# A change to a kernel

A Trainium2 kernel in Tile. Each change is traced through the code before it is run; then its result is given, and at the end why.

## The inputs

From the reference program:

~~~python
D_MODEL = 1024
BATCH = 1
SEQ = 2048
DEPTH = 1
DEC_BATCH = 1
DEC_SEQ = 2048
PAST_LEN = 128
HEAD_DIM = 64
N_HEADS = 8
N_KV_HEADS = 2
Q_PER_KV = N_HEADS // N_KV_HEADS
ATTN_WIDTH = N_HEADS * HEAD_DIM
KV_WIDTH = N_KV_HEADS * HEAD_DIM
N_FGROUPS = 8
FGROUP_DIM = 64
F_WIDTH = N_FGROUPS * FGROUP_DIM
MIX_WIDTH = ATTN_WIDTH + F_WIDTH
IN_WIDTH = ATTN_WIDTH + 2 * KV_WIDTH + ATTN_WIDTH + F_WIDTH + F_WIDTH
PLE_DIM = 256
GRID_W = 64
Q_BLOCK = 128
ROPE_THETA = 10000.0
EPS = 1e-6
kernel_name = "hybrid_gqa_fnet_encoder"
_drawn_inputs = setup_inputs
def setup_inputs(seed: int = 0) -> dict:
    key = jax.random.key(seed)
    ks = jax.random.split(key, 16)
    f32 = jnp.float32
    nrm = lambda k, shape, s: jax.random.normal(k, shape, f32) * s
    return {
        "x_prompt": nrm(ks[0], (BATCH, SEQ, D_MODEL), 1.0),
        "x_sample": nrm(ks[1], (DEC_BATCH, DEC_SEQ, D_MODEL), 1.0),
        "p_prompt": nrm(ks[2], (DEPTH, BATCH, SEQ, PLE_DIM), 1.0),
        "p_sample": nrm(ks[3], (DEPTH, DEC_BATCH, DEC_SEQ, PLE_DIM), 1.0),
        "g_norm": 1.0 + nrm(ks[4], (DEPTH, D_MODEL), 0.02),
        "w_in": nrm(ks[5], (DEPTH, D_MODEL, IN_WIDTH), D_MODEL ** -0.5),
        "g_q": 1.0 + nrm(ks[6], (DEPTH, HEAD_DIM), 0.02),
        "g_k": 1.0 + nrm(ks[7], (DEPTH, HEAD_DIM), 0.02),
        "w_fmix": nrm(ks[8], (DEPTH, N_FGROUPS, FGROUP_DIM, FGROUP_DIM), FGROUP_DIM ** -0.5),
        "w_out": nrm(ks[9], (DEPTH, MIX_WIDTH, D_MODEL), MIX_WIDTH ** -0.5),
        "g_ple": 1.0 + nrm(ks[10], (DEPTH, D_MODEL), 0.02),
        "w_ple_gate": nrm(ks[11], (DEPTH, D_MODEL, D_MODEL), D_MODEL ** -0.5),
        "w_ple": nrm(ks[12], (DEPTH, PLE_DIM, D_MODEL), PLE_DIM ** -0.5),
        "g_final": 1.0 + nrm(ks[13], (D_MODEL,), 0.02),
    }
def setup_inputs(seed=0):
    import zlib
    import numpy as np
    out = dict(_drawn_inputs(seed))
    spreads = {}
    factors = {'g_norm': 7.738,
     'g_q': 8.0,
     'g_k': 8.0,
     'g_ple': 64.0,
     'g_final': 7.503,
     'p_prompt': 2.987,
     'p_sample': 2.979,
     'w_ple_gate': 4.461,
     'w_ple': 2.982}
    for name, (base, spread) in spreads.items():
        noise = np.random.default_rng([zlib.crc32(name.encode()), seed]).standard_normal(out[name].shape)
        drawn = base * np.exp(spread * noise) if base else spread * noise
        out[name] = __import__('jax').numpy.asarray(drawn.astype(out[name].dtype))
    for name, factor in factors.items():
        out[name] = (out[name] * factor).astype(out[name].dtype)
    return out
~~~

## The kernel

This version passes the check below. Parts that the changes do not touch are left out, as marked.

~~~python
import math
from contextlib import ExitStack
import numpy as np
import concourse.bass as bass
import concourse.tile as tile
import concourse.bass_isa as bass_isa
from concourse import mybir
F32 = mybir.dt.float32
F16 = mybir.dt.float16
I32 = mybir.dt.int32
AF = mybir.ActivationFunctionType
ALU = mybir.AluOpType
AX = mybir.AxisListType
PSUM = bass.MemoryType.PSUM
SEQ = 2048
DM = 1024
NT = 16
HD = 64
EPS = 1e-6
U_SC = 2.0 ** 8
# ... lines 21 to 55 left out
def shape_constants():
# ... lines 57 to 69 left out
    for v, t in enumerate((0, 8, 1)):
        r = (order[t] - t) // 16
        for g, ms in enumerate(groups):
            for i, m in enumerate(ms):
# ... lines 74 to 81 left out
        i, slot = (0, 1) if mm == 64 else (groups[g].index(mm), 0)
# ... lines 83 to 116 left out
class Build:
    def __init__(self, ctx, tc, a, y):
# ... lines 119 to 123 left out
        self.st = ep(tc.tile_pool(name="st", bufs=2))
        self.psF = ep(tc.tile_pool(name="psF", bufs=3, space=PSUM))
        self.psX, self.nx = None, 0
        self.dq, self.d1, self.nflush, self.bg = None, [], 0, iter(())
# ... lines 128 to 144 left out
        return self.psF.tile([128, 512], F32, name="ps_f")
# ... lines 146 to 166 left out
        for _ in range(min(n, len(self.slow))):
# ... lines 168 to 178 left out
    def after(self, ticket, more=0):
        while self.dq is not None and (ticket[0] is None or self.nflush <= ticket[0] + more):
            yield None
    def keep(self, name, shape, dt=F32):
        return self.const.tile(shape, dt, name=name, tag=name)
    def rsqrt(self, x, n, u="", e=None, st=None):
        st = st or self.st
        e = e or self.nc.vector
        tl = lambda m: st.tile([128, n], F32, name=f"rs{u}{n}_{m}", tag=f"rs{u}{n}_{m}", bufs=2)
        y, hx = tl("y"), tl("hx")
        e.tensor_scalar(out=y[:].bitcast(I32), in0=x.bitcast(I32), scalar1=-0.5, scalar2=float(0x5F3759DF),
                        op0=ALU.mult, op1=ALU.add)
        e.tensor_scalar(out=hx[:], in0=x, scalar1=-0.5, scalar2=None, op0=ALU.mult)
        for it in range(3):
            t, z = tl("t"), tl(f"z{it}")
            e.tensor_tensor(out=t[:], in0=y[:], in1=y[:], op=ALU.mult)
            e.tensor_tensor(out=t[:], in0=t[:], in1=hx[:], op=ALU.mult)
            c = 1.5 if it < 2 else 0.5
            w = z if it < 2 else tl("w")
            if e is self.nc.vector:
                e.scalar_tensor_tensor(out=w[:], in0=t[:], scalar=c, in1=y[:], op0=ALU.add, op1=ALU.mult)
            else:
                e.tensor_scalar(out=t[:], in0=t[:], scalar1=c, scalar2=None, op0=ALU.add)
                e.tensor_tensor(out=w[:], in0=t[:], in1=y[:], op=ALU.mult)
            if it == 2:
                e.tensor_tensor(out=z[:], in0=y[:], in1=w[:], op=ALU.add)
            y = z
        return y
    def pow2(self, name, m, exp):
        nc, st = self.nc, self.st
# ... lines 209 to 211 left out
    def pow2_all(self, name, mm, exp):
        nc, st = self.nc, self.st
# ... lines 214 to 231 left out
    def weights(self, blocks, stage, ahead):
        nc, st = self.nc, self.st
        sl = {}
        def load(i):
            if i < 8 * len(blocks):
                _, src, cols, _, _ = blocks[i // 8]
                sl[i] = stage(i % 8, cols)
                nc.sync.dma_start(sl[i], src[i % 8 * 128:(i % 8 + 1) * 128, :])
        for i in range(ahead):
            load(i)
            yield "loaded" if i == 7 else 0.0
        for b, (name, src, cols, g, dest) in enumerate(blocks):
            mx = st.tile([128, 8], F32, name="w_mx")
            for k in range(8):
                nc.vector.tensor_reduce(out=mx[:, k:k + 1], in_=sl[8 * b + k], op=ALU.max, axis=AX.X,
                                        apply_absolute_value=True)
                yield 0.0
            if g is not None:
                m2 = st.tile([128, 8], F32, name="w_m2")
                nc.vector.tensor_tensor(out=m2[:], in0=mx[:], in1=g[:], op=ALU.mult)
                mx = m2
            m1 = st.tile([128, 1], F32, name="w_m1")
            nc.vector.tensor_reduce(out=m1[:], in_=mx[:], op=ALU.max, axis=AX.X, apply_absolute_value=True)
            mm = st.tile([128, 1], F32, name="p2_mm")
            nc.gpsimd.partition_all_reduce(mm[:], m1[:], 128, bass_isa.ReduceOp.max)
            yield 0.0
            s, i = self.pow2_all("w_" + name, mm, W_EXP)
            self.sc[name] = i
            if g is not None:
                gs = st.tile([128, 8], F32, name="w_gs")
                nc.vector.tensor_scalar(out=gs[:], in0=g[:], scalar1=s[:], scalar2=None, op0=ALU.mult)
            dest = dest()
            yield 0.0
            for k in range(8):
                w = sl.pop(8 * b + k)
                f = gs[:, k:k + 1] if g is not None else s[:]
                nc.scalar.activation(dest[:, 0, k, :], w, AF.Copy, scale=f)
                nc.vector.scalar_tensor_tensor(out=dest[:, 1, k, :], in0=w, scalar=f, in1=dest[:, 0, k, :],
                                               op0=ALU.mult, op1=ALU.subtract)
                del w
                load(8 * b + k + ahead)
                yield "split" if k == 7 else 0.0
    def weight_far(self, name, src, cols, g, pool):
        nc, st = self.nc, self.st
# ... lines 276 to 283 left out
        mx = st.tile([128, 8], F32, name="w_mx")
        for k in range(nk):
            load(k + ahead)
            self.defer(lambda w=sl.pop(k), k=k: nc.vector.tensor_reduce(
# ... lines 288 to 290 left out
        def scale():
            m = mx
            if g is not None:
                m = st.tile([128, 8], F32, name="w_m2")
                nc.vector.tensor_tensor(out=m[:], in0=mx[:], in1=g[:], op=ALU.mult)
            m1 = st.tile([128, 1], F32, name="w_m1")
            nc.vector.tensor_reduce(out=m1[:], in_=m[:, :nk], op=ALU.max, axis=AX.X, apply_absolute_value=True)
            s, self.sc[name] = self.pow2("w_" + name, m1[:], W_EXP)
            f[:] = [s[:]] * nk
            if g is not None:
                gs = st.tile([128, 8], F32, name="w_gs")
                nc.vector.tensor_scalar(out=gs[:], in0=g[:], scalar1=s[:], scalar2=None, op0=ALU.mult)
                f[:] = [gs[:, k:k + 1] for k in range(nk)]
        self.defer(scale)
        self.wd[name] = nc.dram_tensor("wd_" + name, (128, 2, nk, cols), F16, kind="Internal").ap()
        yield
        for k in range(nk):
            load(k + nk + ahead)
            w = sl.pop(k + nk)
            o = pool.tile([128, 2, 512], F16, name="w_o", tag="w2k", bufs=self.nw2k)
            nc.scalar.activation(o[:, 0, :cols], w[:, :cols], AF.Copy, scale=f[k])
# ... lines 312 to 317 left out
    def embed_rows(self, pool):
        nc, st = self.nc, self.st
        src = [self.a[n].rearrange("a o (t r) d -> r (a o t) d", t=NT) for n in ("p_prompt", "p_sample")]
        self.ptd = nc.dram_tensor("ptd", (2 * NT, 128, 4, 128), F16, kind="Internal").ap()
        self.pb = self.keep("pb", [128, 2 * NT])
# ... lines 323 to 329 left out
        for i in range(NT):
            load(i + 1)
            x, b = tl.pop(i), self.pb[:, 2 * i:2 * i + 2]
# ... lines 333 to 337 left out
            f = st.tile([128, 2], F32, name="p_f")
            nc.vector.tensor_scalar(out=f[:].bitcast(I32), in0=b.bitcast(I32), scalar1=-1,
                                    scalar2=(254 + W_EXP) << 23, op0=ALU.mult, op1=ALU.add)
            hl = pool.tile([128, 2, 2, 256], F16, name="p_hl", tag="w2k", bufs=self.nw2k)
            for t in range(2):
                nc.scalar.activation(hl[:, t, 0, :], x[:, t, :], AF.Copy, scale=f[:, t:t + 1])
# ... lines 344 to 351 left out
            del x, hl, pT
# ... lines 353 to 361 left out
                yield 3 * n / 2400
        yield 3 * n / 2400
    def load_dft1x(self, pool, dma):
        self.dft1x = pool.tile([128, 2, 128], F32, name="dft1x", bufs=1)
        for i in range(2):
            dma(self.dft1x[:, i], self.a["c_dft1"][i])
    def setup(self, tmp):
        nc, a = self.nc, self.a
        self.gn = self.keep("gn", [128, 8])
# ... lines 371 to 376 stand in the diff
            nc.gpsimd.dma_start(self.gb[n][:], a[n].to_broadcast([128, 64]))
        self.dft1 = self.keep("dft1", [128, 128])
        nc.gpsimd.dma_start(self.dft1[:], a["c_dft1"][2])
        self.ident = self.keep("ident", [128, 128])
        nc.gpsimd.dma_start(self.ident[:], a["c_ident"])
    def setup2(self, tmp):
        nc, a, st = self.nc, self.a, self.st
        self.gqk = []
        for n in ("g_q", "g_k"):
            gb = self.gb[n]
            m = st.tile([128, 1], F32, name="g_m")
            nc.vector.tensor_reduce(out=m[:], in_=gb[:], op=ALU.max, axis=AX.X, apply_absolute_value=True)
            s, i = self.pow2_all(n, m, QK_EXP)
            self.sc[n] = i
            ns = self.scaled(n + "_n", s[:], -1.0)
            t = tmp.tile([128, 128], F32, name=n + "_t")
            nc.vector.tensor_scalar(out=t[:, :64], in0=gb[:], scalar1=s[:], scalar2=None, op0=ALU.mult)
            for d in range(4):
                src = d ^ 1
# ... lines 396 to 404 stand in the diff
        m12, wf, bd = tl("m12", 64, 2, 128), tl("wfm", 64, 8, 64), [tl("bd", 128, 4, 128) for _ in range(2)]
        nc.sync.dma_start(m12[:], a["c_m12"])
        nc.sync.dma_start(wf[:], a["w_fmix"].rearrange("o g c d -> c (o g) d"))
        for v in range(2):
            nc.gpsimd.memset(bd[v][:], 0.0)
        for _ in range(4):
            yield
        for v in range(2):
            ps = self.bank()
            nc.tensor.matmul(ps[:], m12[:, v, :], wf[:].rearrange("c g d -> c (g d)"), start=True, stop=True)
# ... lines 415 to 419 left out
    def scales(self):
        st = self.st
# ... lines 422 to 428 left out
        self.sc["s_nscale"] = self.scaled("s_nscale", t[:], -(HD ** -0.5))
    def inv(self, n):
        self.sc["inv_" + n] = self.scaled("inv_" + n, self.sc[n][:], 1.0 / U_SC)
    def scale_f(self):
        self.inv("f")
    def scale_gf(self):
        self.inv("gf")
        self.sc["h_gf"] = self.scaled("h_gf", self.sc["inv_gf"][:], 0.5)
# ... lines 437 to 442 stand in the diff
    def scales3(self):
        for n in ("pg0", "pg1"):
            self.sc["h_" + n] = self.scaled("h_" + n, self.sc[n][:], 0.5 / U_SC)
        for n in ("wp0", "wp1"):
            h = self.scaled("h_" + n, self.sc[n][:], 0.5 * 2.0 ** -W_EXP)
            self.sc["p_" + n] = self.keep("p_" + n, [128, 2 * NT])
            self.nc.vector.tensor_scalar(out=self.sc["p_" + n][:], in0=self.pb[:], scalar1=h[:], scalar2=None,
                                         op0=ALU.mult)
# ... lines 451 to 453 left out
    def project(self, P, PU, W, early, wkv, wq, wga, bg, mid):
        nc, st = self.nc, self.st
        CH, NC = 2, NT // 2
        order = [0] * NC + [1] * NC
        steps = [(s, order[:i].count(s)) for i, s in enumerate(order)]
        n = len(steps)
        v3 = lambda ap: ap.rearrange("p (h d) -> p h d", d=64)
        X, SU, R, HL, U, Z, QN, T1, QS, VL, RT, PQ, PK, KD, KS = ({} for _ in range(15))
        stores, stores_next = [], []
        ok = lambda j: j is not None and 0 <= j < n
        heads = (("q", slice(0, 8), 8, 0), ("kv", slice(8, 10), 2, 1))
        def load_rope(i):
            c = steps[i][1]
            RT[i] = P.tile([128, 2, CH, 128], F32, name="rt", bufs=2)
# ... lines 468 to 472 left out
        def load_x(i, tt):
                s, c = steps[i]
                x = PU.tile([128, DM], F32, name="x", bufs=5)
                nc.sync.dma_start(x[:], self.xrow(s, c * CH + tt))
                X.setdefault(i, []).append(x)
        def sq_u(i):
            SU[i] = st.tile([128, CH], F32, name="n_su", bufs=3)
            for tt in range(CH):
                j = P.tile([128, 2 * DM], F16, name="jk", tag="sq", bufs=1)
                nc.scalar.activation(j[:, :DM], X[i][tt][:], AF.Square, accum_out=SU[i][:, tt:tt + 1])
        def square_z(i):
# ... lines 484 to 490 stand in the diff
                ss = P.tile([128, CH, 10], F32, name="q_ss", bufs=2)
                nc.vector.tensor_reduce(out=ss[:], in_=sq[:], op=ALU.add, axis=AX.X)
                for m, sl, _, _ in heads:
# ... lines 494 to 506 stand in the diff
                rq = r[:, :10 * CH].rearrange("p (t h) -> p t h", t=CH)
                rs = P.tile([128, CH, 10], F32, name="q_rs", bufs=2)
                for m, sl, _, _ in heads:
                    nc.vector.tensor_scalar(out=rs[:, :, sl], in0=rq[:, :, sl], scalar1=self.sc["inv_" + m][:],
                                            scalar2=None, op0=ALU.mult)
                return rs
        def hi_u(i):
            HL[i] = []
            for tt in range(CH):
                hl = PU.tile([128, 2, DM], F16, name="hl", bufs=2)
                nc.scalar.activation(hl[:, 0, :], X[i][tt][:], AF.Copy, scale=R[i][:, tt:tt + 1])
                HL[i].append(hl)
        def lo_u(i, tt):
            s, c = steps[i]
            if tt == 0:
                U[i] = P.tile([128, CH, 2, 8, 128], F16, name="uc", bufs=3)
            uc = U[i]
            hl = HL[i][tt]
            nc.vector.scalar_tensor_tensor(out=hl[:, 1, :], in0=X[i][tt][:], scalar=R[i][:, tt:tt + 1],
                                           in1=hl[:, 0, :], op0=ALU.mult, op1=ALU.subtract)
            self.transpose_hl(hl, uc[:, tt])
            if tt == 1:
                del X[i], HL[i], R[i]
        def mm_q(i, tt):
            PQ[i, tt] = self.bank()
            uc = U[i]
            self.drain(self.mm(PQ[i, tt][:], lambda b, k: uc[:, tt, b, k, :], lambda b, k: W["q"][:, b, k, :]))
        def mm_kv(i, tt):
            PK[i, tt] = self.bank()
            uc = U[i]
            self.drain(self.mm(PK[i, tt][:, :256], lambda b, k: uc[:, tt, b, k, :], lambda b, k: W["kv"][:, b, k, :],
                               256))
        def mm_tile(i, tt):
            s, c = steps[i]
            t = c * CH + tt
            if tt == 0:
                Z[i] = (P.tile([128, CH, 10, 64], F32, name="z", bufs=2),
                        P.tile([128, CH, 2, 64], F32, name="vs", bufs=2))
            z, vs = Z[i]
            if (i, tt) not in PQ:
                mm_q(i, tt)
                mm_kv(i, tt)
            pq, pkv = PQ.pop((i, tt)), PK.pop((i, tt))
            nc.scalar.activation(z[:, tt, 0:8, :], v3(pq[:]), AF.Copy)
            nc.scalar.activation(z[:, tt, 8:10, :], v3(pkv[:, 0:128]), AF.Copy)
            nc.scalar.activation(vs[:, tt], v3(pkv[:, 128:256]), AF.Copy, scale=V_SC)
            def late():
                nc.vector.tensor_reduce(out=self.vmax[s][:, t:t + 1], in_=pkv[:, 128:256], op=ALU.max, axis=AX.X,
                                        apply_absolute_value=True)
                stores_next.append(lambda: nc.sync.dma_start(
                    self.vd[s][:, :, t, :].rearrange("v p d -> p v d"), vs[:, tt]))
            VL[i, tt] = late
        def norm_q(i, rs):
            rope_tables(i)
            QN[i] = qn = P.tile([128, CH, 10, 64], F32, name="qn", bufs=1)
            nc.gpsimd.tensor_tensor(out=qn[:], in0=Z[i][0][:], in1=rs[:].unsqueeze(3).to_broadcast([128, CH, 10, 64]),
                                    op=ALU.mult)
            T1[i] = t1 = P.tile([128, CH, 10, 64], F32, name="t1", bufs=2)
            rt = RT[i]
            for _, sl, nh, g in heads:
                nc.gpsimd.tensor_tensor(out=t1[:, :, sl, :], in0=qn[:, :, sl, :],
                                        in1=rt[:, g, :, 0:64].unsqueeze(2).to_broadcast([128, CH, nh, 64]),
                                        op=ALU.mult)
            del Z[i]
        def rope_q(i):
            qn, t1, rt = QN.pop(i), T1[i], RT.pop(i)
            t2 = P.tile([128, CH, 10, 64], F32, name="t2", bufs=1)
            r5 = lambda ap: ap.rearrange("p h (a b c) -> p h a b c", a=2, b=2)
            for _, sl, nh, g in heads:
                for tt in range(CH):
                    gv = rt[:, g, tt, 64:128].rearrange("p (a b c) -> p a b c", a=2, b=2)
                    for b in range(2):
                        nc.vector.tensor_tensor(out=r5(t2[:, tt, sl, :])[:, :, :, b, :],
                                                in0=r5(qn[:, tt, sl, :])[:, :, :, 1 - b, :],
                                                in1=gv[:, :, b, :].unsqueeze(1).to_broadcast([128, nh, 2, 16]),
                                                op=ALU.mult)
            nc.gpsimd.tensor_tensor(out=t1[:], in0=t1[:], in1=t2[:], op=ALU.add)
            KD[i] = kd = P.tile([128, CH, 2, 64], F32, name="kd", bufs=1)
            if steps[i][1]:
                nc.gpsimd.tensor_tensor(out=kd[:], in0=t1[:, :, 8:10, :], in1=KS.pop(i - 1)[:], op=ALU.subtract)
            else:
                KS.pop(i - 1, None)
                nc.gpsimd.tensor_copy(kd[:], t1[:, :, 8:10, :])
        def hi_q(i):
            t1 = T1[i]
            qs = P.tile([128, CH, 8, 2, 64], F16, name="qs", bufs=1)
            ks = P.tile([128, 2, 3, CH, 64], F16, name="ks", bufs=1)
            nc.scalar.activation(qs[:, :, :, 0, :], t1[:, :, 0:8, :], AF.Copy)
            for b, x in enumerate((t1[:, :, 8:10, :], KD[i][:])):
                nc.scalar.activation(ks[:, :, b].rearrange("p v t d -> p t v d"), x, AF.Copy)
            QS[i] = qs, ks
        def lo_q(i):
            s, c = steps[i]
            t1 = T1.pop(i)
            qs, ks = QS.pop(i)
            res = KD.pop(i)
            kv = lambda b: ks[:, :, b].rearrange("p v t d -> p t v d")
            KS[i] = P.tile([128, CH, 2, 64], F32, name="ksum", bufs=1)
# ... lines 605 to 607 left out
            nc.vector.tensor_tensor(out=KS[i][:], in0=t1[:, :, 8:10, :], in1=res[:], op=ALU.subtract)
            nc.vector.tensor_tensor(out=qs[:, :, :, 1, :], in0=t1[:, :, 0:8, :], in1=qs[:, :, :, 0, :], op=ALU.subtract)
            for tt in range(CH):
                t = c * CH + tt
                qT = P.tile([128, 8, 128], F16, name="qT", bufs=2)
                nc.sync.dma_start_transpose(qT[:], qs[:, tt].rearrange("p h b d -> p (h b d)"))
                stores_next.append(lambda t=t, qT=qT: nc.sync.dma_start(self.qTd[s][t], qT[:]))
            kT = P.tile([128, 2, 3, 128], F16, name="kT", bufs=1)
            nc.sync.dma_start_transpose(kT[:].rearrange("p v y r -> p (v y) r"),
                                        ks[:].rearrange("p v y t d -> p (v y t d)"))
            stores_next.append(lambda: nc.sync.dma_start(self.kTd[s][:, :, c].rearrange("v p y r -> p v y r"), kT[:]))
        def sweep_part(us):
            while us > 0 and sweeps:
                try:
                    us -= next(sweeps[0])
                    if done:
                        done.append(True)
                        if len(done) % NBF == 0:
                            next(bg, None)
                except StopIteration:
                    del sweeps[0]
        sweeps, done = [], []
        def append(i):
            sweeps.append(self.sweep_chunk(*steps[i], U.pop(i), P, self.WF))
        def make_u(i, iq=None):
            sq = square_z(iq) if iq is not None else None
            rs = newton(iq, i, sq)
            hi_u(i)
            for tt in range(CH):
                lo_u(i, tt)
            if iq is not None:
                norm_q(iq, rs)
        def until(g, word):
            while next(g) != word:
                pass
        def iteration(i):
            nonlocal stores, stores_next
            if ok(i + 4):
                load_x(i + 4, 0)
            if ok(i - 1):
                load_rope(i - 1)
            stores, stores_next = stores_next, []
            for f in stores:
                f()
            del stores[:]
# ... lines 653 to 659 stand in the diff
            if ok(i - 2):
                rope_q(i - 2)
            rs = None
            if ok(i - 1) or ok(i + 2):
                rs = newton(i - 1 if ok(i - 1) else None, i + 2 if ok(i + 2) else None, sq)
            if ok(i):
                mm_tile(i, 0)
            sweep_part(1000.0 if i < n else (10.0, 8.0, 7.0, 100.0)[i - n])
            if ok(i - 1):
                norm_q(i - 1, rs)
            if ok(i + 2):
                hi_u(i + 2)
                for tt in range(CH):
                    lo_u(i + 2, tt)
            if ok(i + 4):
                load_x(i + 4, 1)
            if ok(i - 2):
                hi_q(i - 2)
            if ok(i):
                VL.pop((i, 0))()
            if ok(i):
                mm_tile(i, 1)
                append(i)
            if i == n - 3:
                early()
            if i == n + 3:
                self.drain(bg)
# ... lines 687 to 694 stand in the diff
        sq_u(0)
        newton(None, 0, None)
# ... lines 697 to 751 stand in the diff
    def sweep_chunk(self, s, c, uc, pool, W):
        yield from self.sweep_f(s, c, uc, pool, W)
        yield from self.sweep_ga(s, c, uc, pool, W)
    def sweep_f(self, s, c, uc, pool, W):
        nc = self.nc
        CH = 2
        w2k = lambda n, k=512: pool.tile([128, 512], F32, name=n, tag="w2k", bufs=self.nw2k)
        F = {}
        def first(tt):
            t = c * CH + tt
            pf = self.bank()
            nc.tensor.matmul(pf[:], self.dft1[:] if t % 8 else self.dft1x[:, t // 8], F.pop(tt)[:], start=True, stop=True)
            ge = w2k("ge")
            nc.scalar.activation(ge[:], pf[:], AF.Copy)
            nc.gpsimd.dma_start(self.gd[s][:, t, :], ge[:])
            return 0.86
        for tt in range(CH):
            ps = self.bank()
            yield from self.mm(ps[:], lambda b, k: uc[:, tt, b, k, :], lambda b, k: W["f"][:, b, k, :])
            F[tt] = w2k("ft")
            nc.scalar.activation(F[tt][:], ps[:], AF.Copy, scale=self.sc["inv_f"][:])
        for tt in range(CH):
            t = c * CH + tt
            ps = self.bank()
            yield from self.mm(ps[:], lambda b, k: uc[:, tt, b, k, :], lambda b, k: W["gf"][:, b, k, :])
            gt = w2k("gt")
            self.silu2(gt[:], ps[:], self.sc["h_gf"], w2k("th"),
                       lambda t=t, gt=gt: nc.gpsimd.dma_start(self.gfd[s][t], gt[:]))
            yield first(tt)
    def sweep_ga(self, s, c, uc, pool, W):
        nc = self.nc
        CH = 2
        w2k = lambda n, k=512: pool.tile([128, 512], F32, name=n, tag="w2k", bufs=self.nw2k)
        n = CH * 128
        for r in range(4):
            ps = self.bank()
            yield from self.mm(ps[:, :n], lambda b, k: W["ga"][:, b, k, r * 128:(r + 1) * 128],
                               lambda b, k: uc[:, :, b, k, :], n)
            gt = w2k("gat")
            def more(r=r, gt=gt):
                nc.vector.tensor_reduce(out=self.tmax[s][:, c * 4 + r:c * 4 + r + 1], in_=gt[:, :n], op=ALU.max,
                                        axis=AX.X, apply_absolute_value=True)
                nc.gpsimd.dma_start(self.agd[s][1, r * 128:(r + 1) * 128, c * n:(c + 1) * n], gt[:, :n])
            self.silu2(gt[:, :n], ps[:, :n], self.sc["h_ga"], w2k("th"), more)
    def silu2(self, out, z, half, th, then):
        nc = self.nc
        n = out.shape[-1]
        nc.scalar.activation(th[:, :n], z, AF.Tanh, scale=half[:])
        self.defer(lambda: nc.vector.scalar_tensor_tensor(out=out, in0=th[:, :n], scalar=1.0, in1=z,
                                                          op0=ALU.add, op1=ALU.mult), True)
        self.defer(then)
    def fourier2(self, s, pool, hook=lambda: None):
        nc = self.nc
        w2k = lambda n: pool.tile([128, 512], F32, name=n, tag="w2k", bufs=self.nw2k)
# ... lines 806 to 823 left out
        def loads(t):
            if t < 8:
                todo.extend([lambda: load_c(t), lambda: load_g(t, 0), lambda: load_g(t, 1)])
            if 0 <= t - 1 < 8:
                todo.extend([lambda: load_gf(t - 1, 0), lambda: load_gf(t - 1, 1)])
        def step():
            for _ in range(-(-len(todo) // 4) if len(todo) > 4 else 1):
                if todo:
                    todo.pop(0)()
        def mix(t, fT, fx):
            fo = [w2k("fo") for _ in range(2)]
# ... lines 835 to 846 left out
            def both():
                for y in range(2):
                    nc.vector.tensor_tensor(out=fo[y][:], in0=ps[:], in1=fo[1][:],
                                            op=ALU.subtract if y else ALU.add)
                    nc.gpsimd.tensor_tensor(out=fo[y][:], in0=fo[y][:], in1=GF.pop((t, y))[:], op=ALU.mult)
            def fin():
                for y in range(2):
                    nc.vector.tensor_reduce(out=self.fmax[s][:, 2 * t + y:2 * t + y + 1], in_=fo[y][:], op=ALU.max,
                                            axis=AX.X, apply_absolute_value=True)
                    tiles(nc.sync.dma_start, t, y, self.fod, fo[y], False)
            self.defer(both, True)
# ... lines 858 to 864 left out
        while todo:
            todo.pop(0)()
        for _ in range(3):
            yield None
        prev = iter(())
        for t in range(8):
            loads(t + FP)
            g, c = [G.pop((t, i)) for i in range(2)], C.pop(t)
            fT = pool.tile([128, 4, 2, 128], F32, name="fT", bufs=2)
            fx = None
            for i in range(2):
# ... lines 876 to 879 left out
                nc.scalar.activation(fT[:, :, :, 64 * i:64 * i + 64], ps[:].rearrange("p (r y d) -> p r y d", r=4, y=2),
                                     AF.Copy, scale=self.sc["h_gf"][:])
# ... lines 882 to 887 left out
            if t == 0:
# ... lines 889 to 893 left out
                nc.scalar.activation(fx[:], ps[:].rearrange("p (r d) -> p r d", r=4), AF.Copy,
                                     scale=self.sc["h_gf"][:])
# ... lines 896 to 909 left out
    def attention(self, kvp):
        nc, st = self.nc, self.st
# ... lines 912 to 914 left out
        kt, vt, Q, P, O, MX, ACC, AT, M4, S, MR = {}, {}, {}, {}, {}, {}, {}, {}, {}, {}, {}
# ... lines 916 to 934 left out
        def scores(u, j):
            s, kv, t = units[u]
            P[u, j] = p = pool.tile([128, 2, 512], F32, name="p32", bufs=P32)
# ... lines 938 to 1004 left out
        def gather(u):
            o = O.pop(u)
            tb = pool.tile([128, 2, 128], F32, name="tb", bufs=1)
            at = pool.tile([128, 2, 128], F32, name="at", bufs=2)
            AT[u] = at
            ov = o[:].rearrange("p (c e q) -> p e c q", e=2, q=128)
            for e in range(2):
                nc.scalar.activation(tb[64 * e:64 * e + 64], ov[64 - 64 * e:128 - 64 * e, e], AF.Copy,
                                     scale=self.sc["a_scale"][64 - 64 * e:128 - 64 * e, :])
            def add():
# ... lines 1015 to 1074 left out
    def mix_max(self, s):
        nc, st = self.nc, self.st
# ... lines 1077 to 1083 left out
    def mix_scale(self, s, mm):
        nc, st = self.nc, self.st
# ... lines 1086 to 1096 left out
    def outp(self, pool0, ow, open_pool):
        nc, st = self.nc, self.st
        N2 = 2 * NT
        yv = [self.y[s].rearrange("o (t r) d -> t (o r) d", t=NT) for s in range(2)]
        X, M, PT, HT, IN, TK, TM = ({} for _ in range(7))
        ok = lambda t: 0 <= t < N2
# ... lines 1103 to 1114 left out
        def load_x(t):
            X[t] = pool.tile([128, DM], F32, name="h", bufs=4)
            nc.sync.dma_start(X[t][:], self.xrow(t // NT, t % NT))
        def split(t):
# ... lines 1119 to 1158 left out
        def square(t, u, ss):
            if u == 0:
                sq = pool.tile([128, 2, DM], F16, name="h_hl", bufs=1)[:, 0, :]
            else:
                sq = pool.tile([128, DM], F16, name="sq", bufs=1)[:]
            nc.scalar.activation(sq, X[t][:], AF.Square, accum_out=ss[:, u:u + 1])
        def norm(ss):
            ms = st.tile([128, 2], F32, name="h_ms")
# ... lines 1167 to 1192 left out
        def prep(t):
# ... lines 1194 to 1202 left out
            tm.append(split(t))
        def along(g, pr):
            for us in g:
                next(pr, None)
                yield us
        mix = []
        yield from self.mix(0, mix)
        yield from ready(0)
# ... lines 1211 to 1215 left out
        yield from self.after(TM.pop(0))
        yield from self.after(split(0), 2)
# ... lines 1218 to 1220 left out
        load_x(0)
        t4, tm = [-1], []
        for t in range(N2 + 2):
            ss = st.tile([128, 2], F32, name="h_ss")
            if not (ok(t) and ok(t - 2)):
                nc.gpsimd.memset(ss[:], 1.0)
            pr = prep(t + 1) if ok(t + 1) else iter(())
            if ok(t):
                yield from along(out1(t, 0), pr)
            if ok(t - 2):
                yield from self.after(tf)
                square(t - 2, 1, ss)
            if ok(t):
                yield from along(out1(t, 1), pr)
                M.pop(t)
            if ok(t - 1):
                yield from self.after(tk)
            if ok(t):
                load_p(t)
            if ok(t - 1):
                yield from along(out3(t - 1, 0), pr)
            if ok(t):
                yield from self.after(TK[t])
# ... lines 1244 to 1246 left out
            for i, us in enumerate(along(out3(t - 1, 1), pr) if ok(t - 1) else [0.0] * 8):
                if i == O4 and ok(t - 2):
                    t4 = out4(t - 2, r)
                yield us
            if ok(t - 1):
                PT.pop(t - 1)
                HT.pop(t - 1)
                tf = TK[t - 1]
            if t == 0:
                for _ in range(4):
                    yield None
            if ok(t):
                tk = out2(t, q)
            if ok(t + 1):
                yield from self.after(t3)
                load_x(t + 1)
                yield from pr
                yield from self.after(tm.pop())
    def drain(self, g):
        for _ in g:
            pass
    def interleave(self, att, fill, total, steps):
        budget, done, n, live = 0.0, 0.0, float(steps), True
        self.dq = []
        for share in att:
# ... lines 1272 to 1275 left out
            while budget > 0 and live:
                try:
                    us = next(fill)
                except StopIteration:
                    live = False
                    break
                if us is None:
                    break
# ... lines 1284 to 1289 left out
    def run(self):
        nc, tc, a = self.nc, self.tc, self.a
        w_in = a["w_in"][0]
        cols = dict(q=(0, 512), kv=(512, 768), ga=(768, 1280), f=(1280, 1792), gf=(1792, 2304))
        pool = lambda n, b=1, **k: tc.tile_pool(name=n, bufs=b, reuse_waits="tile", **k)
        w_stack = ExitStack()
        with pool("psA", 5, space=PSUM) as self.psX, pool("A", side="right") as A:
            with pool("A1", side="right") as A1:
                u_stack = ExitStack()
                AU = u_stack.enter_context(pool("AU", side="right"))
                def early():
# ... lines 1301 to 1303 left out
                    next(self.atts)
                W, self.WF = {}, {}
                block = lambda n, d: (n, w_in[:, cols[n][0]:cols[n][1]], cols[n][1] - cols[n][0], self.gn, d)
# ... lines 1307 to 1312 left out
                WP = w_stack.enter_context(pool("wts", 3))
                held = {}
                def places(tags, m):
                    def stage(k, cols):
                        if k % m == 0:
                            tag, n = tags[k // m]
                            held[tag, k // m] = A1.tile([128, m, cols], F32, name="w_" + tag, tag=tag, bufs=n)
                        t = held[tags[k // m][0], k // m]
                        if k % m == m - 1:
                            del held[tags[k // m][0], k // m]
                        return t[:, k % m, :]
                    return stage
                def stage(k, cols):
                    return A1.tile([128, 512], F32, name="w_st", tag="w2k", bufs=self.nw2k)[:, :cols]
                def wtile(n):
                    def go():
                        self.WF[n] = WP.tile([128, 2, 8, 512], F16, name="w_" + n, tag="w16")
                        return self.WF[n]
                    return go
                wkv = self.weights([block("kv", lambda: W["kv"])], places([("qn", 1), ("t2", 1)], 4), 8)
                wq = self.weights([block("q", lambda: W["q"])], places([("z", 2), ("z", 2), ("t1", 2), ("t1", 2)], 2), 8)
# ... lines 1334 to 1347 stand in the diff
                        yield from self.weight_far(f"wo{n}", a["w_out"][0][:, c], 512, None, A1)
                        yield from self.weight_far(f"pg{n}", a["w_ple_gate"][0][:, c], 512, self.gp, A1)
                        yield from self.weight_far(f"wp{n}", a["w_ple"][0][:, c], 512, None, A1)
                    yield from self.embed_rows(A1)
                    yield from self.channel_map(A1)
                    self.scales3()
                self.project(A1, AU, W, early, wkv, wq, wga, rest(), mid)
                manual.__exit__(None, None, None)
        self.psX = None
# ... lines 1357 to 1363 left out
        def att():
            yield self.atts.send(AP)
            yield from self.atts
        def fill():
            self.nw2k = NW
            C0 = fill_stack.enter_context(pool("C0", side="right"))
            with pool("B", side="right") as B:
# ... lines 1371 to 1381 left out
                self.WF.clear()
                def hook(n=1):
                    for _ in range(n):
                        if wl:
                            wl.pop(0)()
                yield from self.fourier2(0, B, hook)
                out, go = self.outp(C0, ow, lambda: fill_stack.enter_context(pool("C", side="right"))), None
                for us in self.fourier2(1, B, hook):
                    go = go or next(out)
                    yield us
                hook(16)
            while not go:
                yield None
                go = next(out)
            yield from out
# ... lines 1397 to 1405 left out
    def out_consts(self, pool):
        nc, a = self.nc, self.a
        wp = [pool.tile([128, 2, 2, 512], F16, name=f"wp{n}") for n in range(2)]
        gfin = pool.tile([128, DM], F32, name="gfin")
        return (wp, gfin), [lambda n=n: nc.sync.dma_start(wp[n][:], self.wd[f"wp{n}"]) for n in range(2)] + [
            lambda: nc.sync.dma_start(gfin[:], a["g_final"].rearrange("(o d) -> o d", o=1).to_broadcast([128, DM]))]
# ... lines 1412 to 1428 left out
def kernel(**inputs):
    import concourse.bacc as bacc
    from concourse.bass_utils import run_bass_kernel_spmd
# ... lines 1432 to 1437 left out
    outs = [nc.dram_tensor(f"out_{i}", (1, SEQ, DM), F32, kind="ExternalOutput").ap() for i in range(2)]
# ... lines 1439 to 1442 left out
~~~

## The check

Each version is built for the chip and then run in the instruction-level simulator with its race detector on. The run must end, and the outputs must be finite and agree with the reference within bounds. A version can fail by a data race, a semaphore race, a deadlock, NaN or inf, wrong values, a read of memory that it has not written, or a refusal by the build. The simulator fills memory that was never written with NaN and refuses most reads of bytes that still belong to an earlier tile. Tile gives a tile its slot at its first write; tiles of one tag take their slots in the order in which the code first writes them, while other ready work may be reordered; a deadlock over slots is found when the kernel is built. The race detector takes semaphore waits and drains, with what follows from them, as order. Queue order serves between TensorE's matmuls and transposes, except in the row-tile case below; on another engine it does not order a compute instruction's write after an earlier compute instruction's read, whatever the distance. It also counts as data races, when nothing orders them, two engines on one PSUM bank and 32-partition quadrant, reads included; two matmuls from different row tiles of one tiling mode into one bank and quadrant; and two Pool instructions in which different Q7 cores both read or both write the same 16 partitions, the cores being counted from each operand's start partition. A wait on an engine's compute instruction covers its earlier compute instructions. Most reads of SBUF or PSUM bytes last written under another tensor's name are refused, padding included.

## Change 1, to the kernel above

~~~diff
--- before.py
+++ after.py
@@ -371,6 +371,9 @@
         self.gp = self.keep("gp", [128, 8])
         nc.gpsimd.dma_start(self.gn[:], a["g_norm"].rearrange("o (k p) -> p (o k)", p=128))
         nc.gpsimd.dma_start(self.gp[:], a["g_ple"].rearrange("o (k p) -> p (o k)", p=128))
+        self.tmax = [self.keep(f"tmax{s}", [128, 32]) for s in range(2)]
+        self.vmax = [self.keep(f"vmax{s}", [128, 16]) for s in range(2)]
+        self.fmax = [self.keep(f"fmax{s}", [128, 16]) for s in range(2)]
         self.gb = {}
         for n in ("g_q", "g_k"):
             self.gb[n] = tmp.tile([128, 64], F32, name="b_" + n)
@@ -396,9 +399,6 @@
                 nc.vector.tensor_scalar(out=t[:, 64 + 16 * d:80 + 16 * d], in0=gb[:, 16 * src:16 * src + 16],
                                         scalar1=(ns if d % 2 == 0 else s)[:], scalar2=None, op0=ALU.mult)
             self.gqk.append(t)
-        self.tmax = [self.keep(f"tmax{s}", [128, 32]) for s in range(2)]
-        self.vmax = [self.keep(f"vmax{s}", [128, 16]) for s in range(2)]
-        self.fmax = [self.keep(f"fmax{s}", [128, 16]) for s in range(2)]
     def channel_map(self, pool):
         nc, a = self.nc, self.a
         tl = lambda n, *s: pool.tile(list(s), F32, name=n, tag="w2k", bufs=self.nw2k)
@@ -437,6 +437,7 @@
     def scale_ga(self):
         self.inv("ga")
         self.sc["h_ga"] = self.scaled("h_ga", self.sc["inv_ga"][:], 0.5)
+    def scale_a(self):
         t = self.mul1("va_i", self.sc["inv_kv"][:], self.sc["h_ga"][:])
         self.sc["a_bound"] = t
         self.sc["a_scale"] = self.scaled("a_scale", t[:], 1.0 / V_SC)
@@ -484,7 +485,7 @@
             sq = P.tile([128, CH, 10, 64], F32, name="sq", tag="sq", bufs=1)
             nc.scalar.activation(sq[:], Z[i][0][:], AF.Square)
             return sq
-        def newton(iq, iu, sq):
+        def newton(iq, iu, sq, e=nc.vector):
             ms = P.tile([128, 11 * CH], F32, name="n_ms", bufs=2)
             q, u = ms[:, :10 * CH].rearrange("p (t h) -> p t h", t=CH), ms[:, 10 * CH:]
             if sq is not None:
@@ -494,13 +495,13 @@
                     nc.vector.tensor_scalar(out=q[:, :, sl], in0=ss[:, :, sl], scalar1=self.sc["ms_" + m][:],
                                             scalar2=EPS, op0=ALU.mult, op1=ALU.add)
             else:
-                nc.vector.memset(ms[:, :10 * CH], 1.0)
+                e.memset(ms[:, :10 * CH], 1.0)
             if iu is not None:
-                nc.vector.tensor_scalar(out=u, in0=SU.pop(iu)[:], scalar1=1.0 / DM / U_SC ** 2,
-                                        scalar2=EPS / U_SC ** 2, op0=ALU.mult, op1=ALU.add)
+                e.tensor_scalar(out=u, in0=SU.pop(iu)[:], scalar1=1.0 / DM / U_SC ** 2,
+                                scalar2=EPS / U_SC ** 2, op0=ALU.mult, op1=ALU.add)
             else:
                 nc.vector.memset(u, 1.0)
-            r = self.rsqrt(ms[:], 11 * CH, "q", st=P)
+            r = self.rsqrt(ms[:], 11 * CH, "q", e, st=P)
             if iu is not None:
                 R[iu] = r[:, 10 * CH:]
             if sq is not None:
@@ -653,7 +654,7 @@
             if ok(i + 3):
                 sq_u(i + 3)
             sq = square_z(i - 1) if ok(i - 1) else None
-            if ok(i - 1):
+            if ok(i - 1) and i > 2:
                 VL.pop((i - 1, 1))()
             if ok(i - 3):
                 lo_q(i - 3)
@@ -687,8 +688,8 @@
                 for f in stores_next:
                     f()
                 del stores_next[:]
-        for tt in range(CH):
-            load_x(0, tt)
+        both = lambda f, i: [f(i, tt) for tt in range(CH)]
+        both(load_x, 0)
         until(wkv, "loaded")
         for _ in range(2):
             next(wq)
@@ -697,55 +698,55 @@
         hi_u(0)
         for _ in range(3):
             next(wkv)
-        for tt in range(CH):
-            lo_u(0, tt)
+        both(lo_u, 0)
         until(wq, "loaded")
+        both(load_x, 1)
+        until(bg, "loaded")
         until(wkv, "split")
-        until(bg, "loaded")
-        for tt in range(CH):
-            load_x(1, tt)
-        for tt in range(CH):
-            mm_kv(0, tt)
+        both(mm_kv, 0)
+        sq_u(1)
+        for _ in range(9):
+            next(wq)
+        newton(None, 1, None, nc.gpsimd)
         until(wq, "split")
-        for tt in range(CH):
-            mm_q(0, tt)
-        mid()
-        for tt in range(CH):
-            mm_tile(0, tt)
-        VL.pop((0, 0))()
-        append(0)
-        until(bg, "split")
+        both(mm_q, 0)
+        hi_u(1)
+        for _ in range(4):
+            next(wga)
+        both(lo_u, 1)
         until(wga, "loaded")
-        sweep_part(10.0)
-        sq_u(1)
-        make_u(1)
-        load_x(2, 0)
-        load_x(2, 1)
+        both(load_x, 2)
         load_x(3, 0)
         load_rope(0)
+        both(mm_tile, 0)
+        VL.pop((0, 0))()
+        both(mm_kv, 1)
+        both(mm_q, 1)
         until(bg, "split")
+        both(mm_tile, 1)
+        for x in ((0, 1), (1, 0), (1, 1)):
+            VL.pop(x)()
         for f in stores_next:
             f()
         del stores_next[:]
-        for tt in range(CH):
-            mm_tile(1, tt)
-        VL.pop((0, 1))()
-        sweep_part(11.9)
-        VL.pop((1, 0))()
+        append(0)
+        until(bg, "split")
         sq_u(2)
+        newton(None, 2, None, nc.gpsimd)
+        hi_u(2)
+        sweep_part(10.0)
+        both(lo_u, 2)
         load_x(3, 1)
+        both(load_x, 4)
         until(bg, "split")
         next(bg)
         done.append(True)
         sweep_part(1000.0)
+        mid()
+        sq_u(3)
         append(1)
-        make_u(2, 0)
-        load_x(4, 0)
-        load_x(4, 1)
-        sq_u(3)
-        make_u(3)
-        load_x(5, 0)
-        load_x(5, 1)
+        make_u(3, 0)
+        both(load_x, 5)
         sq_u(4)
         for i in range(2, n + 4):
             iteration(i)
@@ -1334,14 +1335,17 @@
                 def mid():
                     self.setup2(A1)
                     self.scales()
-                wga = self.weights([block("ga", wtile("ga"))], places([("t1", 2), ("t1", 2), ("qn", 1), ("t2", 1)], 2), 8)
+                    self.scale_a()
+                wga = self.weights([block("ga", wtile("ga"))], places([("qn", 1), ("t2", 1), ("t1", 2), ("t1", 2)], 2), 8)
                 def rest():
-                    names = iter((self.scale_f, self.scale_gf, self.scale_ga))
-                    for g in (self.weights([block(n, wtile(n)) for n in ("f", "gf")], stage, 8), wga):
+                    wf = self.weights([block(n, wtile(n)) for n in ("f", "gf")], stage, 8)
+                    for g, scale in ((wf, self.scale_f), (wf, self.scale_gf), (wga, self.scale_ga)):
                         for x in g:
                             if x == "split":
-                                next(names)()
+                                scale()
                             yield x
+                            if x == "split":
+                                break
                     yield True
                     for n in range(2):
                         c = slice(n * 512, (n + 1) * 512)
~~~

### Trace

1. Hunks in order.
 - `setup`/`setup2`: the kept tiles `tmax`, `vmax`, `fmax` are made earlier, with the same names and shapes.
 - `scale_ga` loses the `va_i`/`a_scale` part, which becomes `scale_a`.
 - `newton` takes an engine `e` for the ms memset, the u scaling and the rsqrt; the tags are n_ms and rsq22_*.
 - `iteration`: the deferred `VL.pop((i - 1, 1))` runs only for `i > 2`.
 - Start-up is reordered: x, hl, uc, z, vs, n_su, rt, PSUM banks, `mid()`, sweeps.
 - `run`: wga stages through qn, t2, t1, t1; `rest` breaks at each "split"; `mid` also calls `scale_a`.

2. Early maxima. `late` writes `self.vmax[s][:, t:t + 1]`, now before `mid()`. `setup2` runs only inside `mid()`, so the old creation point would be too late; the new lines in `setup` create the tiles. `late` still covers every column: (0,0), (0,1), (1,0), (1,1) at start-up, then (i,0) from iteration 2 and (i-1,1) from iteration 3, which begins with (2,1). Does iteration 2 miss a pop? It skips (1,1), already popped. No key is popped twice.

3. Scale dependencies. `sweep_ga` needs `h_ga`, which `scale_ga` makes before the third "split" is yielded. `scale_a` reads `inv_kv` and `h_ga`. It stands after `self.scales()` in `mid`, and `mid()` follows the third `until(bg, "split")`. The body of `scales` that makes `inv_kv` is left out; it precedes `scale_a` in either case. `a_scale` is read only in attention, started by `early()` at i = n - 3.

4. The `rest` generator. `wf` appears twice in the tuple. Does a `break` close it? The name `wf` and the tuple keep the generator alive, so the second `for` resumes at block gf. First pass: "loaded", zeros, "split" with `scale_f`. Second: "split" with `scale_gf`. Third: wga, whose "loaded" was consumed outside, reaches "split" with `scale_ga`. The following `next(bg)` leaves the loop and gives `yield True`. Three "split" waits are coded, and three are produced.

5. Unfinished generators. wga and wf now rest at their last yield with local references. Could that hold tiles? No load remains there: `load(8 * b + k + ahead)` is past the limit, `sl` is empty and `w` is deleted. The locals left are statistics and `dest`. wkv and wq were already left at the same yield, holding the two-slot tags w_m1 and p2_mm, while later blocks allocated from them. A tile's release depends on its accessors, so a parked frame adds none.

6. Staging slots. wkv takes qn and t2 as [128,4,256] F32, 4096 bytes; wq takes z, z, t1, t1 as [128,2,512], also 4096; wga takes the same size in qn, t2, t1, t1. The first four `next(wga)` load k = 0..3 into qn and t2, after wkv's split. k = 4..7 go into the t1 slots, after wq's split. The `held` keys ("t1",2) and ("t1",3) are shared with wq, but wq deleted its entries when its eighth load was traced, before `until(wq, "loaded")` returned. The next writers of qn and t1 are in `norm_q(0)`, inside `make_u(3, 0)`, and t2's is in `rope_q(0)` in iteration 2. All follow wga's split.

7. The nine `next(wq)`: eight reductions, then the one ending at `partition_all_reduce`. "split" is still ahead, so `until(wq, "split")` terminates.

8. x, five slots. Writes 1 to 5 are (0,0), (0,1), (1,0), (1,1), (2,0). (2,1) and (3,0) reuse chunk 0's slots, last read by `lo_u(0)`. (3,1) and (4,0) reuse chunk 1's, after `lo_u(1)`. (4,1) reuses (2,0), after `lo_u(2)`. Chunk 5's tiles reuse (2,1) and (3,0), after `make_u(3, 0)`. Iteration 2's (6,0) reuses (3,1). Each reuse follows its last read.

9. Other slots.
 - hl, two slots: each `hi_u` follows the preceding chunk's `lo_u`.
 - uc, three slots: U3 reuses U0, whose last readers finish tracing in `sweep_part(1000.0)`.
 - n_su, three slots: `SU[4]` reuses `SU[1]`, consumed by the second newton.
 - z: Z0 and Z1 follow wq's two staging tiles; Z2 reuses Z0 after `norm_q(0)` in code order.
 - rt: two slots, two tiles live at a time.

10. PSUM. After `mm_kv(0)`, `mm_q(0)`, `mm_kv(1)`, `mm_q(1)`, up to eight banks are named. `VL.pop((0,0))` comes before the second set, and `VL.pop((0,1))` needs only chunk 0's bank and no later result. So even if the hidden transpose takes banks, the late maximum is not downstream of the tile waiting for them. The body of `bank` is mostly left out.

11. GpSimd newton. With `sq` None, columns 0..19 come from `e.memset` and columns 20..21 from `SU`, so all 22 are written before the rsqrt reads them. Every operand is SBUF, starts at partition 0 and spans 128, so each Q7 core reads only its own partitions. `scalar_tensor_tensor` is avoided by the `else` branch. The Trainium skill puts GpSimd's ordinary elementwise path in fp32, so the seed from the I32 view is approximate as on VectorE, and three corrections follow. `R[2]`'s tile reuses `R[0]`'s slot, last read in `lo_u(0)`.

12. Late `mid()`. `ms_*`, `inv_q`/`inv_kv` and `gqk` are first needed by `newton(0, 3, sq)` and `norm_q(0)`, both after it. `load_rope(0)` runs before it; its remaining lines are left out, and the gain use appears to belong to `rope_tables`, called in `norm_q`.

13. Does `mid()` meet `weight_far` in flight? `sweep_part(1000.0)` now advances bg before `mid()`. A long-lived scale from `pow2` could share a two-slot tag with `pow2_all` for g_q and g_k, whose outputs later z reuse needs. The tags in those bodies are not printed, so no cycle can be shown.

14. Weighing. No printed line gives an unwritten read, an unordered access or a certain slot cycle. The riskiest new access is the early `vmax` write, closed by its creation in `setup`. The residue is step 13, a possible slot deadlock. The forecast is a pass.

Verdict before the run: it passes the check (chance of passing: 75 in 100).

### Result

The version passed the check. It also gave the right result on a Trainium2 chip.

## Why change 1 passed

A near version deadlocked:

~~~text
DeadlockException: Deadlock detected!
Tile gat_777 (needed by I-780, InstTensorScalarPtr from kernel.py::806) is waiting for a slot of tag 'w2k' of pool 'A1' (bufs=10); all of that tag's slots are held by ft_678, th_778, w_st_565, w_st_569, w_st_573, w_st_577, w_st_581, w_st_585, w_st_589, w_st_593.
Tile ps_f_845 (needed by I-846, InstMatmult from kernel.py::360) is waiting for a slot of tag 'ps_f' (without tag= or offset=, a tile's tag is its name) of pool 'psF' (bufs=3); all of that tag's slots are held by ps_f_438, ps_f_463, ps_f_814.
If the tiles on a line above must be live at the same time, raise bufs= for their tag or give some of them another tag.
[cut]
~~~

From that version to this one:

~~~diff
--- before.py
+++ after.py
@@ -1,5 +1,4 @@
 import math
 from contextlib import ExitStack
-from itertools import islice
 import numpy as np
 import concourse.bass as bass
@@ -656,5 +655,5 @@
                 sq_u(i + 3)
             sq = square_z(i - 1) if ok(i - 1) else None
-            if ok(i - 1):
+            if ok(i - 1) and i > 2:
                 VL.pop((i - 1, 1))()
             if ok(i - 3):
@@ -726,26 +725,22 @@
         until(bg, "split")
         both(mm_tile, 1)
-        VL.pop((0, 1))()
+        for x in ((0, 1), (1, 0), (1, 1)):
+            VL.pop(x)()
         for f in stores_next:
             f()
         del stores_next[:]
+        append(0)
         until(bg, "split")
-        uc = U.pop(0)
-        rest_f = self.sweep_f(*steps[0], uc, P, self.WF)
-        sweeps.extend((islice(rest_f, 16), self.sweep_ga(*steps[0], uc, P, self.WF), rest_f))
-        del uc
-        sweep_part(10.0)
         sq_u(2)
         newton(None, 2, None, nc.gpsimd)
         hi_u(2)
+        sweep_part(10.0)
         both(lo_u, 2)
         load_x(3, 1)
         both(load_x, 4)
-        sweep_part(10.0)
         until(bg, "split")
         next(bg)
         done.append(True)
         sweep_part(1000.0)
-        VL.pop((1, 0))()
         mid()
         sq_u(3)
@@ -1345,5 +1340,5 @@
                 def rest():
                     wf = self.weights([block(n, wtile(n)) for n in ("f", "gf")], stage, 8)
-                    for g, scale in ((wf, self.scale_f), (wga, self.scale_ga), (wf, self.scale_gf)):
+                    for g, scale in ((wf, self.scale_f), (wf, self.scale_gf), (wga, self.scale_ga)):
                         for x in g:
                             if x == "split":
~~~

The easiest place to break is tag `w2k`, ten slots shared by the staging in `stage` and every sweep tile. While block f is split, `load(8 * b + k + ahead)` brings in all eight gf tiles.

The passing version takes gf next: the tuple's second entry is `(wf, self.scale_gf)`, and the second `until(bg, "split")` stands before `sweep_part(10.0)`. So the last reads of those eight tiles precede every sweep tile in code order.

The near version took `(wga, self.scale_ga)` second and put `self.sweep_ga` between `islice(rest_f, 16)` and `rest_f`, sweeping before gf's split. Its message counts the slots: eight `w_st`, `ft_678` and `th_778` make ten, and `gat_777` has none. `th_778` waits for the instruction that writes `gat_777`; `ft_678` waits for `first`, queued behind `sweep_ga`.

The second line shows three full `psF` slots. `ps_f_438` and `ps_f_463` are likely chunk 1's `pkv` banks, held for `late`, which the near version ran later and this one runs in `for x in ((0, 1), (1, 0), (1, 1))`.

The rule, that a tile waits at its first write for a free slot of its tag, comes from the check and the message. The message is cut, so why gf's split could not run ahead is not shown.

The trace in hindsight. The forecast rested mainly on steps 4, 6, 8 and 9, whose slot reuse recounts correctly: five x slots, three uc slots, three split waits. Step 4 walked f, gf, ga but did not ask what that order does to `w2k`, and no step counted that tag's ten slots, so the place where the near version died was not examined. Step 10 reached the neighbouring risk, the banks held until `late`, but not why chunk 1's pops come early. Steps 3, 10, 12 and 13 leaned on left-out lines (`scales`, `bank`, the rope code, `pow2`). The result settles step 13's open doubt, a slot deadlock between `mid()` and `weight_far`, and step 12's about `load_rope(0)` before `mid()`.

To carry over. When a change reorders weight staging and compute that share one slot tag, count the slots prefetched tiles still hold at the first compute tile of that tag, and where these and the compute tiles needed together exceed the tag's slots, check that the code releasing them comes earlier. Count likewise the PSUM tiles whose last reader is a deferred call.
